# A change to a kernel

A Trainium2 kernel in Tile. Each change is traced through the code before it is run; then its result is given, and at the end why.

## The inputs

From the reference program:

~~~python
D_MODEL = 1024
BATCH = 1
SEQ = 1024
DEPTH = 1
EPS = 1e-6
ROPE_THETA = 500000.0
ROPE_FRACTION = 4
ROT_HEAD_DIM = 64
ROPE_DIM = ROT_HEAD_DIM // ROPE_FRACTION
Q_BLOCK = 128
MAX_POS_OFFSET = 2048
DA_HEADS = 4
DA_QK_DIM = 64
DA_V_DIM = 2 * DA_QK_DIM
DA_WIDTH = DA_HEADS * DA_V_DIM
DS_HEADS = 8
DS_KV_HEADS = 2
DS_HEAD_DIM = 64
DS_WIDTH = DS_HEADS * DS_HEAD_DIM
IDX_HEADS = 8
IDX_DIM = 64
TOPK_MAX = 256
MEM_TOKENS = 256
MEM_HEADS = 4
MEM_HEAD_DIM = 128
MEM_WIDTH = MEM_HEADS * MEM_HEAD_DIM
PEER_HEADS = 8
PEER_N_KEYS = 128
PEER_N_EXPERTS = PEER_N_KEYS * PEER_N_KEYS
PEER_QUERY_DIM = 128
PEER_HALF = PEER_QUERY_DIM // 2
PEER_TOPK = 16
PEER_CHUNK = 128
DA_Q_COLS = DA_HEADS * 2 * DA_QK_DIM
DA_K_COLS = DA_HEADS * 2 * DA_QK_DIM
DA_V_COLS = DA_WIDTH
DS_Q_COLS = DS_WIDTH
DS_K_COLS = DS_KV_HEADS * DS_HEAD_DIM
DS_V_COLS = DS_KV_HEADS * DS_HEAD_DIM
IX_Q_COLS = IDX_HEADS * IDX_DIM
IX_K_COLS = IDX_DIM
IX_W_COLS = IDX_HEADS
GATE_COLS = 2 * D_MODEL
def setup_inputs(seed: int = 0) -> dict:
    key = jax.random.key(seed)
    ks = jax.random.split(key, 24)
    f32 = jnp.float32
    def nrm(k, shape, scale):
        return jax.random.normal(k, shape, f32) * scale
    def gain(k, shape):
        return 1.0 + 0.02 * jax.random.normal(k, shape, f32)
    D = D_MODEL
    x = nrm(ks[0], (BATCH, SEQ, D), 1.0)
    mem = nrm(ks[1], (BATCH, MEM_TOKENS, D), 1.0)
    positions = jnp.arange(SEQ, dtype=jnp.int32)[None, :] + jax.random.randint(ks[2], (BATCH, 1), 0, MAX_POS_OFFSET, dtype=jnp.int32)
    return {
        "x": x,
        "mem": mem,
        "positions": positions,
        "norm_mix_g": gain(ks[3], (DEPTH, D)),
        "w_in": nrm(ks[4], (DEPTH, D, IN_COLS), D ** -0.5),
        "da_lambda": nrm(ks[5], (DEPTH, 4, DA_QK_DIM), 0.1),
        "da_subln_g": gain(ks[6], (DEPTH, DA_V_DIM)),
        "w_branch_a": nrm(ks[7], (DEPTH, DA_WIDTH, D), DA_WIDTH ** -0.5),
        "w_branch_b": nrm(ks[8], (DEPTH, DS_WIDTH, D), DS_WIDTH ** -0.5),
        "gate_bias": nrm(ks[9], (DEPTH, GATE_COLS), 0.02),
        "w_out": nrm(ks[10], (DEPTH, D, D), D ** -0.5),
        "norm_mem_g": gain(ks[11], (DEPTH, D)),
        "mem_kv_norm_g": gain(ks[12], (DEPTH, D)),
        "w_mem_q": nrm(ks[13], (DEPTH, D, MEM_WIDTH), D ** -0.5),
        "w_mem_kv": nrm(ks[14], (DEPTH, D, 2 * MEM_WIDTH), D ** -0.5),
        "w_mem_o": nrm(ks[15], (DEPTH, MEM_WIDTH, D), MEM_WIDTH ** -0.5),
        "norm_ffn_g": gain(ks[16], (DEPTH, D)),
        "peer_w_q": nrm(ks[17], (DEPTH, D, PEER_HEADS * PEER_QUERY_DIM), D ** -0.5),
        "peer_sub_keys": nrm(ks[18], (DEPTH, PEER_HEADS, 2, PEER_N_KEYS, PEER_HALF), PEER_HALF ** -0.5),
        "peer_u": nrm(ks[19], (DEPTH, PEER_N_EXPERTS, D), D ** -0.5),
        "peer_v": nrm(ks[20], (DEPTH, PEER_N_EXPERTS, D), PEER_TOPK ** -0.5),
        "final_norm_g": gain(ks[21], (D,)),
    }
def setup_inputs(seed=0):
    import zlib
    import numpy as np
    out = dict(_drawn_inputs(seed))
    spreads = {}
    factors = {'da_subln_g': 4.08,
     'gate_bias': 7.612,
     'norm_mem_g': 8.0,
     'mem_kv_norm_g': 7.699,
     'norm_ffn_g': 26.512,
     'final_norm_g': 7.565}
    for name, (base, spread) in spreads.items():
        noise = np.random.default_rng([zlib.crc32(name.encode()), seed]).standard_normal(out[name].shape)
        drawn = base * np.exp(spread * noise) if base else spread * noise
        out[name] = __import__('jax').numpy.asarray(drawn.astype(out[name].dtype))
    for name, factor in factors.items():
        out[name] = (out[name] * factor).astype(out[name].dtype)
    return out
~~~

## The kernel

This version passes the check below. Parts that the changes do not touch are left out, as marked.

~~~python
import math
from contextlib import ExitStack
import concourse.bass as bass
import concourse.tile as tile
from concourse import mybir
from concourse._compat import with_exitstack
from concourse.masks import make_identity
F32 = mybir.dt.float32
F32R = mybir.dt.float32r
I32 = mybir.dt.int32
U32 = mybir.dt.uint32
AF = mybir.ActivationFunctionType
OP = mybir.AluOpType
AX = mybir.AxisListType
PSUM = bass.MemoryType.PSUM
DRAM = bass.MemoryType.DRAM
P = 128
# ... lines 18 to 25 stand in the diff
TAKEN = -3.0e38
INV_FREQ = [500000.0 ** (-2.0 * i / 16.0) for i in range(8)]
C_DAQ, C_DAK, C_DAV, C_DSQ, C_DSK, C_IXQ, C_IXK, C_GATE = 0, 512, 1024, 1536, 2048, 2304, 2816, 2888
NSEL = 256
PH = 8
TOPK = 16
# ... lines 32 to 34 left out
class Pace:
    def __init__(self, tc):
        self.lanes, self.tc = {}, tc
    def add(self, lane, gen, each=None, lag=0):
        e = self.lanes.setdefault(lane, [[], 0.0])
        e[0].append((gen, each, lag))
# ... lines 41 to 61 left out
class K:
    def __init__(self, tc, a, out, dbg=None):
        self.tc, self.nc, self.a, self.out, self.dbg = tc, tc.nc, a, out, dbg
        self.pace = Pace(tc)
    def dump(self, name, ap):
        if self.dbg is not None and name in self.dbg:
            self.nc.sync.dma_start(self.dbg[name], ap)
    def pool(self, name, bufs=1, side=None, space=None):
# ... lines 70 to 77 left out
    def acc(self):
        return self.ps.tile([P, 512], F32, name="acc", bufs=self.abufs)
    def tps(self):
        return self.ps.tile([P, 512], F32, name="tps", bufs=2)
# ... lines 82 to 84 left out
    def whole(self, what, g):
        return (what, g) in WHOLE
    def parts(self, pool, shape, name, whole, bufs=1):
        if whole:
            return [pool.tile(shape, F32, name=f"{name}0", bufs=bufs)]
        return [pool.tile(shape, F32R, name=f"{name}{j}", bufs=bufs) for j in range(2)]
    def put(self, src, dst):
        if len(dst) == 1:
            self.nc.scalar.activation(dst[0], src, AF.Copy)
        else:
            self.split(src, dst[0], dst[1])
# ... lines 96 to 103 left out
    def rstd(self, x, width, junk, n=1):
        nc, sm = self.nc, self.sm
        ss = sm.tile([P, n], F32, name="ss")
        for j in range(n):
            nc.scalar.activation(junk[:, j * width:(j + 1) * width], x[:, j * width:(j + 1) * width], AF.Square,
                                 accum_out=ss[:, j:j + 1])
        v = sm.tile([P, n], F32, name="msq")
        nc.vector.tensor_scalar(v, ss, 1.0 / width, EPS, op0=OP.mult, op1=OP.add)
        r = sm.tile([P, n], F32, name="rstd")
        nc.gpsimd.tensor_tensor(r, v, self.mhalf[:, :n], op=OP.pow)
        return r
# ... lines 115 to 119 left out
        for half in range(2):
# ... lines 121 to 129 left out
    def wstream(self, segs, nk, width, whole):
        nc = self.nc
        for k in range(0, nk, 2):
            raw = self.wp.tile([P, 2, 512], F32, name="wraw", bufs=self.wraw)
            o = 0
            for src, c0, c in segs:
                nc.sync.dma_start(raw[:, :, o:o + c],
                                  src[k * P:(k + 2) * P, c0:c0 + c].rearrange("(k p) c -> p k c", p=P))
                o += c
            for j in range(2):
                if whole:
                    yield [raw[:, j]]
                    continue
# ... lines 143 to 149 stand in the diff
                l, r = pair(k, w, j)
                self.mm3(o[j][:, :n], l, r, k == 0, k == nk - 1)
            self.pace.tick(outs * (4 if whole else 3) * 0.216 * n / 512)
# ... lines 153 to 159 stand in the diff
                nc.sync.dma_start(raw, w[k * P:(k + 1) * P].rearrange("p (h c) -> p h c", h=2))
                for h in range(2):
                    x = [raw[:, h]]
                    if len(T) == 2:
                        x = self.parts(self.wp, [P, 512], "w", False, 4)
                        self.put(raw[:, h], x)
# ... lines 166 to 171 left out
    def by_token(self, T, width=512):
        return lambda k, w, j: ([t[:, k, j * P:(j + 1) * P] for t in T], [x[:, :width] for x in w])
    def by_column(self, T):
        return lambda k, w, j: ([x[:, j * P:(j + 1) * P] for x in w], [t[:, k] for t in T])
    def setup(self, ctx):
        nc, tc, a = self.nc, self.tc, self.a
        E = ctx.enter_context
        self.cp = E(self.pool("consts"))
        self.sm = E(self.pool("small", bufs=4))
# ... lines 181 to 193 left out
        half = 8
# ... lines 195 to 199 left out
        self.gb = cp.tile([P, 16], F32, name="gb")
        with self.pool("setup") as sp:
# ... lines 202 to 216 left out
            c1 = 6.28125
# ... lines 218 to 247 left out
    def scratch(self, shape, name):
        return self.dr.tile(shape, F32, name=name)
    def rope(self, dst, src, b, groups):
# ... lines 251 to 255 left out
        cb = self.cosb[:, b, :].rearrange("p (t d) -> p t d", t=2)[:, None].to_broadcast([P, groups, 2, 8])
        sb = self.sinb[:, b, :].rearrange("p (t d) -> p t d", t=2)[:, None].to_broadcast([P, groups, 2, 8])
        nc.vector.tensor_tensor(r1[:, :groups], sv, cb, op=OP.mult)
        nc.vector.tensor_tensor(r2[:, :groups], sv[:, :, ::-1, :], sb, op=OP.mult)
        nc.vector.tensor_tensor(dst.rearrange("p (g d) -> p g d", d=64)[:, :, :16].rearrange("p g (t d) -> p g t d", t=2),
# ... lines 261 to 267 stand in the diff
            self.pp = pp = E(self.pool("pp"))
            self.wp = E(self.pool("wP"))
            self.scr2 = (pp, "x", "h", X_BUFS[g], D)
            gm = self.gain(pp, a["norm_mix_g"], "gmix")
            for i, b in enumerate(blks):
                x = pp.tile([P, D], F32, name="x", bufs=X_BUFS[g])
                nc.sync.dma_start(x, a["x"][0, b * P:(b + 1) * P])
                h = pp.tile([P, D], F32, name="h", bufs=X_BUFS[g])
# ... lines 276 to 282 stand in the diff
                t = pp.tile([P, 512], F32, name="tok", bufs=3)
                nc.scalar.activation(t[:, :width], o[:, :width], AF.Copy)
                return t
            def transposed(src, n=4):
                t = self.tps()
                for j in range(n):
                    nc.tensor.transpose(t[:, j * P:(j + 1) * P], src[:, j * P:(j + 1) * P], self.ident)
# ... lines 290 to 335 left out
            def use_ixq(i, b, o):
# ... lines 337 to 343 left out
                for j in range(2):
                    r, o = slice(64 * j, 64 * j + 64), slice(64 - 64 * j, 128 - 64 * j)
# ... lines 346 to 353 stand in the diff
                nc.scalar.activation(hi, p, AF.Copy, scale=scale)
                nc.vector.scalar_tensor_tensor(lo, p, scale, hi.bitcast(F32), op0=OP.mult, op1=OP.subtract)
                for m in range(2):
                    for j, t in enumerate((hi, lo)):
                        d, t = dst(m, j), t[64 * m:64 * m + 64].bitcast(F32)
                        nc.sync.dma_start(d, t if d.ndim == 2 else t.rearrange("d (h c) -> d h c", h=4))
            def use_k(dst, scale, at):
# ... lines 361 to 366 left out
            def use_dsq(i, b, o):
                t = pp.tile([P, 512], F32, name="tok", bufs=3)
                nc.scalar.activation(t.rearrange("p (r g d) -> p g r d", r=4, g=2),
                                     o.rearrange("p (g r d) -> p g r d", g=2, r=4), AF.Copy)
                s = o.rearrange("p (g r d) -> p g r d", g=2, r=4)
                d = t.rearrange("p (r g d) -> p g r d", r=4, g=2)
                for gg in range(2):
                    self.rope_view(d[:, gg], s[:, gg], b, 4)
                spill(lambda m, j: self.dsq[i, :, m, j], transposed(t), -0.125)
# ... lines 376 to 383 stand in the diff
                self.setup_keys()
                self.memory_T(hp)
            project([(w_in, C_DAQ, 512)], 512, use_k(self.daq, 0.125, True))
            self.pace.add("fill", self.gates(g, hT), FILL_EACH[g], FILL_LAG)
            if g == 0:
                self.pace.add("fill", self.memory_kv(), FILL_EACH[g], FILL_LAG)
# ... lines 390 to 392 left out
    def fill(self, w, nk, c0, width, outs, operands, n, whole=False):
        nc, fp = self.nc, self.fp
        o = [self.fps.tile([P, 512], F32, name="fill", bufs=2) for _ in range(outs)]
        per = 512 // width
        for k in range(0, nk, 2 * per):
            raw = fp.tile([P, 2 * per, width], F32, name="fraw", bufs=2)
            nc.sync.dma_start(raw, w[k * P:(k + 2 * per) * P, c0:c0 + width].rearrange("(k p) c -> p k c", p=P))
            for i in range(0, 2 * per, per):
                x = [raw[:, i:i + per]]
                if not whole:
                    x = self.parts(fp, [P, per, width], "f", False, 2)
                    self.put(raw[:, i:i + per], x)
                for kk in range(per):
                    for j in range(outs):
                        l, r = operands(k + i + kk, [t[:, kk] for t in x], j)
                        self.mm3(o[j][:, :n], l, r, k + i + kk == 0, k + i + kk == nk - 1)
                    yield outs * (4 if whole else 3) * 0.216 * n / 512
        self.filled = o
    def by_col(self, T):
        return lambda k, x, j: ([t[:, j * P:(j + 1) * P] for t in x], [t[:, k] for t in T])
# ... lines 413 to 423 stand in the diff
        r1 = self.pp.tile([P, 8, 2, 8], F32, name="r1", bufs=1)
        r2 = self.pp.tile([P, 8, 2, 8], F32, name="r2", bufs=1)
        sv = s[:, :, :16].rearrange("p g (t d) -> p g t d", t=2)
        cb = self.cosb[:, b, :].rearrange("p (t d) -> p t d", t=2)[:, None].to_broadcast([P, groups, 2, 8])
        sb = self.sinb[:, b, :].rearrange("p (t d) -> p t d", t=2)[:, None].to_broadcast([P, groups, 2, 8])
# ... lines 429 to 432 left out
    def select(self, blks, pp):
        nc = self.nc
        nb = len(blks)
        sp = pp
# ... lines 437 to 488 left out
    def transpose_to(self, pool, src, kt0, n):
# ... lines 490 to 493 left out
        d = pool.tile([P, 512], F32, name="pT", bufs=3)
        nc.scalar.activation(d[:, :n * P], t[:, :n * P], AF.Copy)
        return d
    def chunks(self, n):
        if n <= 512:
            return [(0, n)]
# ... lines 500 to 506 stand in the diff
    def least(self, m, n):
# ... lines 508 to 510 left out
    def expo(self, e, parts, nm, scale):
        nc = self.nc
        z = self.sm.tile([P, 2], F32, name="z")
        for j, (c0, c, s) in enumerate(parts):
            nc.scalar.activation(e[:, c0:c0 + c], s, AF.Exp, bias=nm, scale=scale, accum_out=z[:, j:j + 1])
        if len(parts) == 2:
            nc.vector.tensor_tensor(z[:, 0:1], z[:, 0:1], z[:, 1:2], op=OP.add)
# ... lines 518 to 539 stand in the diff
                    for m in range(2):
                        e = tp.tile([P, SM], F32, name="row", bufs=NR)
                        parts = []
                        mx = self.sm.tile([P, 2], F32, name="mx")
                        for j, (c0, c) in enumerate(self.chunks(n)):
                            o = self.acc()
# ... lines 546 to 559 left out
                    nc.vector.scalar_tensor_tensor(es[0][:, :n], es[1][:, :n], cf, es[0][:, :n], op0=OP.mult, op1=OP.add)
                    for k0 in range(0, b + 1, 4):
                        kn = min(4, b + 1 - k0)
                        aT = self.transpose_to(tp, es[0], k0, kn)
                        for j in range(kn):
# ... lines 565 to 579 stand in the diff
                qs = self.twice(tp, self.dsq[i].rearrange("d g a c -> d (g a) c"), LD)
                po = self.ps.tile([P, 512], F32, name="po", bufs=1)
                rz = self.sm.tile([P, 8], F32, name="rz")
                for h in range(8):
                    gg, rr = divmod(h, 4)
                    e = tp.tile([P, SM], F32, name="row", bufs=NR)
                    mx = self.sm.tile([P, 2], F32, name="mx")
                    parts = []
                    for j, (c0, c) in enumerate(self.chunks(n)):
# ... lines 589 to 592 left out
                        nc.vector.tensor_tensor_reduce(out=e[:, c0:c0 + c], in0=o[:, :c], in1=self.W[b][:, c0:c0 + c],
                                                       scale=1.0, scalar=-TAKEN, op0=OP.add, op1=OP.min,
# ... lines 595 to 598 left out
                    for k0 in range(0, b + 1, 4):
                        kn = min(4, b + 1 - k0)
                        pT = self.transpose_to(tp, e, k0, kn)
                        for j in range(kn):
                            nc.tensor.matmul(po[:, h * 64:(h + 1) * 64], pT[:, j * P:(j + 1) * P],
                                             self.dsv[:, k0 + j, gg * 64:(gg + 1) * 64], start=(k0 + j == 0),
                                             stop=(k0 + j == b))
                    self.pace.tick(n / 512 * 0.87 + (b + 1) * 0.25)
                ob = tp.tile([P, 8, 64], F32, name="ot", bufs=2 - g)
                nc.vector.tensor_tensor(ob, po.rearrange("p (h d) -> p h d", h=8),
                                        rz[:, :, None].to_broadcast([P, 8, 64]), op=OP.mult)
                t = self.tps()
                obf = ob.rearrange("p h d -> p (h d)")
                for j in range(4):
                    nc.tensor.transpose(t[:, j * P:(j + 1) * P], obf[:, j * P:(j + 1) * P], self.ident)
                self.put(t.rearrange("p (k c) -> p k c", k=4), [x[:, 4:, i * P:(i + 1) * P] for x in oT])
            self.pace.drain("fill")
    def phase_G(self, g, oT, mT):
        nc, a = self.nc, self.a
        with ExitStack() as ctx:
            E = ctx.enter_context
            gp = E(self.pool("gp"))
            self.wp = E(self.pool("wG"))
            for half in range(2):
# ... lines 623 to 633 stand in the diff
                    nc.vector.tensor_tensor(m[0, j], m[0, j], m[1, j], op=OP.add)
                    nc.scalar.activation(mT[0][:, c], m[0, j], AF.Copy, scale=0.5)
                    if len(mT) == 1:
                        continue
                    nc.vector.scalar_tensor_tensor(mT[1][:, c], m[0, j], 0.5, mT[0][:, c].bitcast(F32), op0=OP.mult,
                                                   op1=OP.subtract)
    def add_to(self, x):
        def use(i, h, o):
            s = x[:, i, h * 512:(h + 1) * 512]
            self.nc.vector.tensor_tensor(s, s, o, op=OP.add)
        return use
    def phase_O(self, g, mT, x1):
        nc, a = self.nc, self.a
# ... lines 647 to 654 stand in the diff
        nc, a = self.nc, self.a
        T = [pool.tile([P, KD, 256], F32R, name=f"memT{j}") for j in range(2)]
        with self.pool("mem") as mp:
            g = self.gain(mp, a["mem_kv_norm_g"], "gkv")
            for i in range(2):
                x = mp.tile([P, D], F32, name="mem", bufs=2)
# ... lines 661 to 665 left out
    def memory_kv(self):
# ... lines 667 to 672 left out
                t = self.fp.tile([P, 512], F32, name="fout", bufs=2)
                nc.scalar.activation(t[:, :256], self.filled[j][:, :256], AF.Copy)
                nc.sync.dma_start(self.mkd[:, c + j], t[:, :256])
        yield from self.fill(w, KD, 512, 512, 2, lambda k, x, j: ([t[:, k, j * P:(j + 1) * P] for t in self.memT], x), 512)
        for i in range(2):
            t = self.fp.tile([P, 512], F32, name="fout", bufs=2)
            nc.scalar.activation(t, self.filled[i], AF.Copy)
            nc.sync.dma_start(self.mvd[i], t)
    def queries_M(self, g, x1, q, hp):
# ... lines 682 to 702 stand in the diff
            for i in range(2):
# ... lines 704 to 710 stand in the diff
                    nc.vector.reduce_max(mx, s[:, :256], axis=AX.X)
                    nm = self.sm.tile([P, 1], F32, name="nm")
                    nc.vector.tensor_scalar(nm, mx, -sc, None, op0=OP.mult)
                    e = mp.tile([P, 256], F32, name="em", bufs=3)
                    z = self.sm.tile([P, 1], F32, name="zm")
                    nc.scalar.activation(e, s[:, :256], AF.Exp, bias=nm, scale=sc, accum_out=z)
                    r = self.sm.tile([P, 1], F32, name="rm")
                    nc.vector.reciprocal(r, z)
# ... lines 719 to 734 stand in the diff
        nc, a = self.nc, self.a
        with ExitStack() as ctx:
            E = ctx.enter_context
            rp = E(self.pool("rp"))
            self.wp = E(self.pool("wR"))
# ... lines 740 to 777 stand in the diff
        self.rt = rt
# ... lines 779 to 803 left out
    def route(self, b, r):
# ... lines 805 to 807 left out
        for h2 in range(PH // 2):
            so = rt.tile([P, 512], F32, name="so", bufs=1)
# ... lines 810 to 852 left out
        fp = rt.tile([P, PH, TOPK], F32, name="fpos")
# ... lines 854 to 874 left out
    def setup_peer(self, ep):
        nc = self.nc
        self.ep = ep
    def rows(self):
        return self.ep.tile([P, D], F32, name="rows", bufs=R_BUFS)
    def slots(self, b, r):
        nc, ep = self.nc, self.ep
# ... lines 882 to 890 stand in the diff
        nc, a, ep = self.nc, self.a, self.ep
        ii = r["ii"]
        h3 = ep.tile([P, D], F32, name="h3s", bufs=1)
        nc.sync.dma_start(h3, self.h3[b])
        aa = r["aa"] = ep.tile([P, P], F32, name="aa", bufs=3)
# ... lines 896 to 902 left out
    def gathered_v(self, b, r):
        nc, a, ep = self.nc, self.a, self.ep
        w = ep.tile([P, P], F32, name="wexp", bufs=1)
        nc.scalar.activation(w, r["aa"], AF.Gelu)
        nc.vector.tensor_tensor(w, w, r["gg"], op=OP.mult)
# ... lines 908 to 921 left out
    def finish(self, b, o, tiles):
# ... lines 923 to 926 left out
        nc.vector.tensor_tensor(x, x, o, op=OP.add)
        self.norm(h, x, g)
# ... lines 929 to 941 stand in the diff
    def weights(self, blks):
        nc = self.nc
        n_tok = P * len(blks)
        self.Wd = self.scratch([P, P, n_tok], "Wd")
# ... lines 946 to 992 left out
                stores.append(store)
# ... lines 994 to 1009 stand in the diff
                raw = up.tile([P, D], F32, name="uraw", bufs=U_BUFS)
                self.last_load = nc.sync.dma_start(raw, U[e * P:(e + 1) * P]).ins
                uT = [up.tile([P, KD, P], F32R, name=f"uT{j}", bufs=2) for j in range(2)]
                for half in range(2):
# ... lines 1014 to 1020 left out
            def first(e):
                uT = load_u(e)
                o = self.acc()
                for k in range(KD):
                    self.mm3(o, [u[:, k] for u in uT], [x[:, k] for x in h3], k == 0, k == KD - 1)
                self.pace.tick(KD * 3 * 0.216 + 0.6)
                return o
# ... lines 1028 to 1034 stand in the diff
                    t = self.wb.tile([P, 512], F32, name="gelu", bufs=2)
                    nc.scalar.activation(t, o, AF.Gelu)
                    ga[e] = self.scratch([P, 512], f"ga{e}")
# ... lines 1038 to 1053 stand in the diff
                    else:
# ... lines 1055 to 1061 stand in the diff
            def second(gi, cs):
                vs = []
                for e in range(gi * G, gi * G + G):
                    vv = [sp.tile([P, D], F32R, name=f"v{j}", bufs=V_BUFS[j]) for j in range(2)]
                    raw = sp.tile([P, D], F32, name="vraw", bufs=V_BUFS[2])
# ... lines 1067 to 1073 stand in the diff
                        for j in range(G):
                            self.mm3(o, [c[:, i * P:(i + 1) * P] for c in cs[j]], [v[:, ds] for v in vs[j]], j == 0,
                                     j == G - 1)
                        if gi == 0:
                            nc.scalar.activation(accu[:, i, ds], o, AF.Copy)
# ... lines 1079 to 1092 left out
        self.ps = new.enter_context(self.pool(name, space=PSUM))
        self.abufs = abufs
        return new
    def run(self, ctx):
        self.W = {}
        self.gate, self.x2, self.h3, self.pq = {}, {}, {}, {}
# ... lines 1099 to 1103 left out
        self.dak = self.scratch([4, 2, 2, 64, S], "dak")
        self.dav = self.scratch([NB, P, 512], "dav")
        self.dsv = kv.tile([P, NB, P], F32, name="dsv")
# ... lines 1107 to 1135 stand in the diff
            self.queries_M(g, x1, q, hp)
            hpp.__exit__(None, None, None)
            with self.pool(f"rh{g}", side="right") as rh:
                self.phase_M(g, x1, q)
                qp.__exit__(None, None, None)
# ... lines 1141 to 1172 stand in the diff
        "peer_sub_keys", "peer_u", "peer_v", "final_norm_g"]
# ... lines 1174 to 1191 left out
~~~

## The check

Each version is built for the chip and then run in the instruction-level simulator with its race detector on. The run must end, and the outputs must be finite and agree with the reference within bounds. A version can fail by a data race, a semaphore race, a deadlock, NaN or inf, wrong values, a read of memory that it has not written, or a refusal by the build. The simulator fills memory that was never written with NaN and refuses most reads of bytes that still belong to an earlier tile. Tile gives a tile its slot at its first write; tiles of one tag take their slots in the order in which the code first writes them, while other ready work may be reordered; a deadlock over slots is found when the kernel is built. The race detector takes semaphore waits and drains, with what follows from them, as order. Queue order serves between TensorE's matmuls and transposes, except in the row-tile case below; on another engine it does not order a compute instruction's write after an earlier compute instruction's read, whatever the distance. It also counts as data races, when nothing orders them, two engines on one PSUM bank and 32-partition quadrant, reads included; two matmuls from different row tiles of one tiling mode into one bank and quadrant; and two Pool instructions in which different Q7 cores both read or both write the same 16 partitions, the cores being counted from each operand's start partition. A wait on an engine's compute instruction covers its earlier compute instructions. Most reads of SBUF or PSUM bytes last written under another tensor's name are refused, padding included.

## Change 1, to the kernel above

~~~diff
--- before.py
+++ after.py
@@ -18,8 +18,10 @@
 S = 1024
 D = 1024
 NB = S // P
-GB = 4
-GT = GB * P
+GROUPS = [[0, 1], [2, 3], [4, 5, 6, 7]]
+NG = 4
+ND = NB - NG
+DT = ND * P
 KD = D // P
 EPS = 1e-6
 NEG = -1.0e30
@@ -143,7 +145,7 @@
                 w = self.parts(self.wp, [P, 512], "w", False, 4)
                 self.put(raw[:, j, :width], [t[:, :width] for t in w])
                 yield w
-    def product(self, segs, nk, width, pair, n=512, outs=4, whole=False):
+    def product(self, segs, nk, width, pair, n, outs, whole=False):
         o = [self.acc() for _ in range(outs)]
         for k, w in enumerate(self.wstream(segs, nk, width, whole)):
             for j in range(outs):
@@ -153,7 +155,7 @@
         return o
     def by_pairs(self, w, nk, T, use):
         nc = self.nc
-        for p in range(0, GB, 2):
+        for p in range(0, self.GB, 2):
             o = [[self.acc() for _ in range(2)] for _ in range(2)]
             for k in range(nk):
                 raw = self.wp.tile([P, 2, 512], F32, name="wraw", bufs=2)
@@ -261,7 +263,7 @@
                                 r1[:, :groups], r2[:, :groups], op=OP.add)
     def phase_P(self, g, st, hp, hT):
         nc, a = self.nc, self.a
-        blks = range(g * GB, (g + 1) * GB)
+        blks = self.blks
         w_in = a["w_in"][0]
         with ExitStack() as ctx:
             E = ctx.enter_context
@@ -276,7 +278,7 @@
                 self.norm(h, x, gm)
                 self.to_T(h, hT, i * P)
             def project(segs, width, use):
-                o = self.product(segs, KD, width, self.by_token(hT, width), width, whole=len(hT) == 1)
+                o = self.product(segs, KD, width, self.by_token(hT, width), width, self.GB, len(hT) == 1)
                 for i, b in enumerate(blks):
                     use(i, b, o[i])
             def copy(o, width):
@@ -346,8 +348,10 @@
                     nc.scalar.activation(q[r, j], p[r], AF.Copy)
                     nc.vector.tensor_tensor(q[o, j], p[r], q[r, j].bitcast(F32), op=OP.subtract)
                 index(b)
-            project([(w_in, C_IXQ, 512)], 512, use_ixq)
-            self.pace.add("select", self.select([b for b in blks if b >= 2], st), SELECT_EACH[g])
+            chosen = [b for b in blks if b >= 2]
+            if chosen:
+                project([(w_in, C_IXQ, 512)], 512, use_ixq)
+                self.pace.add("select", self.select(chosen, st), SELECT_EACH[g])
             def spill(dst, p, scale):
                 hi = pp.tile([P, 512], F32R, name="qhi", bufs=2)
                 lo = pp.tile([P, 512], F32R, name="qlo", bufs=2)
@@ -376,8 +380,8 @@
             def use_dav(i, b, o):
                 t = copy(o, 512)
                 nc.sync.dma_start(self.dav[b], t)
-            self.daq = self.scratch([4, 2, 2, 64, GT], f"daq{g}")
-            self.dsq = self.scratch([GB, 64, 2, 2, 512], f"dsq{g}")
+            self.daq = self.scratch([4, 2, 2, 64, self.GT], f"daq{g}")
+            self.dsq = self.scratch([self.GB, 64, 2, 2, 512], f"dsq{g}")
             project([(w_in, C_DAK, 512)], 512, use_k(self.dak, 1.0, False))
             project([(w_in, C_DAV, 512)], 512, use_dav)
             if g == 0:
@@ -413,11 +417,11 @@
     def gates(self, g, hT):
         nc = self.nc
         for c in range(0, 16, 2):
-            yield from self.fill(self.a["w_in"][0], KD, C_GATE + c * P, 256, 2, self.by_col(hT), GT, len(hT) == 1)
+            yield from self.fill(self.a["w_in"][0], KD, C_GATE + c * P, 256, 2, self.by_col(hT), self.GT, len(hT) == 1)
             for j in range(2):
-                t = self.fp.tile([P, 512], F32, name="fout", bufs=2)
-                nc.scalar.activation(t, self.filled[j], AF.Tanh, bias=self.gb[:, c + j:c + j + 1], scale=0.5)
-                self.gate[g, c + j] = self.scratch([P, 512], f"G{g}_{c + j}")
+                t = self.fp.tile([P, 512], F32, name="fout", bufs=2)[:, :self.GT]
+                nc.scalar.activation(t, self.filled[j][:, :self.GT], AF.Tanh, bias=self.gb[:, c + j:c + j + 1], scale=0.5)
+                self.gate[g, c + j] = self.scratch([P, self.GT], f"G{g}_{c + j}")
                 nc.sync.dma_start(self.gate[g, c + j], t)
     def rope_view(self, d, s, b, groups):
         nc = self.nc
@@ -500,7 +504,7 @@
         c = -(-n // (2 * P)) * P
         return [(0, c), (c, n - c)]
     def twice(self, pool, src, bufs):
-        q = pool.tile([P, 4, 512], F32R, name="q", bufs=bufs)
+        q = pool.tile([P, 4, 512], F32R, name="q", bufs=bufs)[:, :, :src.shape[-1]]
         for r in range(2):
             self.nc.gpsimd.dma_start(q[64 * r:64 * r + 64], src)
         return q
@@ -518,22 +522,20 @@
         return z[:, 0:1]
     def phase_T(self, g, oT, hT):
         nc = self.nc
-        blks = list(range(g * GB, (g + 1) * GB))
+        blks = self.blks
         nk = blks[-1] + 1
         with ExitStack() as ctx:
             tp = ctx.enter_context(self.pool("tp"))
             SM, NR, LD = nk * P, ROWS_T[g], LOADS_T[g]
             self.scr2 = (tp, "row", "row", NR, SM)
-            if g:
-                self.u_each = U_EACH[1]
             for h in range(4):
                 ks = tp.tile([P, 2, SM], F32R, name="k", bufs=LD)
                 qs = self.twice(tp, self.daq[h].rearrange("m a d c -> d (m a) c"), LD)
                 nc.gpsimd.dma_start(ks, self.dak[h].rearrange("m a d c -> (a d) m c")[:, :, :SM])
                 V = tp.tile([P, nk, P], F32, name="V", bufs=LD)
                 nc.sync.dma_start(V, self.dav[:nk, :, h * P:(h + 1) * P].rearrange("b p c -> p b c"))
-                po = self.ps.tile([P, GB, P], F32, name="po", bufs=1)
-                r0 = self.sm.tile([P, GB], F32, name="r0")
+                po = self.ps.tile([P, self.GB, P], F32, name="po", bufs=1)
+                r0 = self.sm.tile([P, self.GB], F32, name="r0")
                 for i, b in enumerate(blks):
                     n = (b + 1) * P
                     es, zs = [], []
@@ -565,15 +567,15 @@
                             nc.tensor.matmul(po[:, i], aT[:, j * P:(j + 1) * P], V[:, k0 + j], start=(k0 + j == 0),
                                              stop=(k0 + j == b))
                     self.pace.tick(2 * n / 512 * 0.87 + (b + 1) * 0.3)
-                ot = tp.tile([P, GB, P], F32, name="ot", bufs=2 - g)
-                nc.vector.tensor_tensor(ot, po, r0[:, :, None].to_broadcast([P, GB, P]), op=OP.mult)
-                on = tp.tile([P, GB, P], F32, name="on", bufs=1)
-                rs = self.rstd(ot.rearrange("p b d -> p (b d)"), P, on.rearrange("p b d -> p (b d)"), GB)
+                ot = tp.tile([P, self.GB, P], F32, name="ot", bufs=2 - g)
+                nc.vector.tensor_tensor(ot, po, r0[:, :, None].to_broadcast([P, self.GB, P]), op=OP.mult)
+                on = tp.tile([P, self.GB, P], F32, name="on", bufs=1)
+                rs = self.rstd(ot.rearrange("p b d -> p (b d)"), P, on.rearrange("p b d -> p (b d)"), self.GB)
                 t = self.tps()
-                for i in range(GB):
+                for i in range(self.GB):
                     nc.vector.scalar_tensor_tensor(on[:, i], ot[:, i], rs[:, i:i + 1], self.sub_g, op0=OP.mult, op1=OP.mult)
                     nc.tensor.transpose(t[:, i * P:(i + 1) * P], on[:, i], self.ident)
-                self.put(t, [x[:, h] for x in oT])
+                self.put(t[:, :self.GT], [x[:, h] for x in oT])
             self.pace.drain("select")
             for i, b in enumerate(blks):
                 n = (b + 1) * P
@@ -623,11 +625,11 @@
                 m = {}
                 for br, name in enumerate(("w_branch_a", "w_branch_b")):
                     o = self.product([(a[name][0], half * 512, 512)], 4, 512, self.by_column([t[:, br * 4:br * 4 + 4] for t in oT]),
-                                     whole=len(oT) == 1)
+                                     self.GT, 4, len(oT) == 1)
                     for j in range(4):
-                        gt = gp.tile([P, 512], F32, name="gt", bufs=10)
+                        gt = gp.tile([P, self.GT], F32, name="gt", bufs=10)
                         nc.sync.dma_start(gt, self.gate[g, br * 8 + half * 4 + j])
-                        nc.vector.scalar_tensor_tensor(gt, gt, 1.0, o[j], op0=OP.add, op1=OP.mult)
+                        nc.vector.scalar_tensor_tensor(gt, gt, 1.0, o[j][:, :self.GT], op0=OP.add, op1=OP.mult)
                         m[br, j] = gt
                 for j in range(4):
                     c = half * 4 + j
@@ -647,8 +649,8 @@
         with ExitStack() as ctx:
             E = ctx.enter_context
             self.wp = E(self.pool("wO"))
-            for i in range(GB):
-                b = g * GB + i
+            for i in range(self.GB):
+                b = self.blks[i]
                 nc.sync.dma_start(x1[:, i], a["x"][0, b * P:(b + 1) * P])
             self.by_pairs(a["w_out"][0], KD, mT, self.add_to(x1))
     def memory_T(self, pool):
@@ -682,21 +684,21 @@
         nc, a = self.nc, self.a
         with self.pool("wM") as self.wp:
             gm = self.gain(hp, a["norm_mem_g"], "gm")
-            T = self.parts(hp, [P, KD, GT], "mhT", self.whole("Q", g))
-            for i in range(GB):
+            T = self.parts(hp, [P, KD, self.GT], "mhT", self.whole("Q", g))
+            for i in range(self.GB):
                 h = hp.tile([P, D], F32, name="h", bufs=H_BUFS[g])
                 self.norm(h, x1[:, i], gm)
                 self.to_T(h, T, i * P)
-            o = self.product([(a["w_mem_q"][0], 0, 512)], KD, 512, self.by_column(T), whole=len(T) == 1)
+            o = self.product([(a["w_mem_q"][0], 0, 512)], KD, 512, self.by_column(T), self.GT, 4, len(T) == 1)
             for h in range(4):
-                nc.scalar.activation(q[:, h], o[h], AF.Copy)
+                nc.scalar.activation(q[:, h], o[h][:, :self.GT], AF.Copy)
     def phase_M(self, g, x1, q):
         nc, a = self.nc, self.a
         sc = 128.0 ** -0.5
         with ExitStack() as ctx:
             mp = ctx.enter_context(self.pool("mq"))
             self.wp = ctx.enter_context(self.pool("wM2"))
-            oT = self.parts(mp, [P, 4, GT], "omT", self.whole("M", g))
+            oT = self.parts(mp, [P, 4, self.GT], "omT", self.whole("M", g))
             mk = mp.tile([P, 4, 256], F32, name="mk")
             nc.sync.dma_start(mk, self.mkd)
             mv = mp.tile([P, 2, 512], F32, name="mv")
@@ -704,7 +706,7 @@
                 nc.sync.dma_start(mv[:, i], self.mvd[i])
             for h in range(4):
                 pT = [self.tps() for _ in range(2)]
-                for i in range(GB):
+                for i in range(self.GB):
                     s = self.acc()
                     nc.tensor.matmul(s[:, :256], q[:, h, i * P:(i + 1) * P], mk[:, h], start=True, stop=True)
                     mx = self.sm.tile([P, 1], F32, name="mxm")
@@ -719,16 +721,16 @@
                     nc.vector.tensor_scalar(e, e, r, None, op0=OP.mult)
                     for m in range(2):
                         nc.tensor.transpose(pT[m][:, i * P:(i + 1) * P], e[:, m * P:(m + 1) * P], self.ident)
-                o = self.acc()
+                o = self.acc()[:, :self.GT]
                 for m in range(2):
-                    p = mp.tile([P, GT], F32, name="pTm", bufs=2)
-                    nc.scalar.activation(p, pT[m], AF.Copy)
+                    p = mp.tile([P, self.GT], F32, name="pTm", bufs=2)
+                    nc.scalar.activation(p, pT[m][:, :self.GT], AF.Copy)
                     nc.tensor.matmul(o, mv[:, m, h * P:(h + 1) * P], p, start=(m == 0), stop=(m == 1))
                 self.put(o, [t[:, h] for t in oT])
                 self.pace.tick(4.0)
             self.by_pairs(a["w_mem_o"][0], 4, oT, self.add_to(x1))
-            for i in range(GB):
-                b = g * GB + i
+            for i in range(self.GB):
+                b = self.blks[i]
                 self.x2[b] = self.scratch([P, D], f"x2_{b}")
                 nc.sync.dma_start(self.x2[b], x1[:, i])
     def phase_R(self, g, x1, rh):
@@ -740,38 +742,39 @@
             gf = self.gain(rh, a["norm_ffn_g"], "gf")
             keysT = rp.tile([P, PH, 256], F32, name="keysT")
             nc.sync.dma_start(keysT, self.keysT)
-            T = [rh.tile([P, KD, GT], F32R, name=f"fT{j}") for j in range(2)]
-            for i in range(GB):
-                b = g * GB + i
+            T = [rh.tile([P, KD, self.GT], F32R, name=f"fT{j}") for j in range(2)]
+            for i in range(self.GB):
+                b = self.blks[i]
                 h = rh.tile([P, D], F32, name="h3", bufs=H_BUFS[g])
                 self.norm(h, x1[:, i], gf)
-                if g == 0:
+                if b < NG:
                     self.h3[b] = self.scratch([P, D], f"h3_{b}")
                     nc.sync.dma_start(self.h3[b], h)
                 self.to_T(h, T, i * P)
-            if g == 1:
-                self.h3T = [self.scratch([P, KD, GT], f"h3Td{j}") for j in range(2)]
+            d = [b for b in self.blks if b >= NG]
+            if d:
+                c0, c1 = (d[0] - NG) * P, (d[-1] + 1 - NG) * P
                 for j in range(2):
-                    nc.sync.dma_start(self.h3T[j], T[j].bitcast(F32))
-            for b in range(g * GB, (g + 1) * GB):
+                    nc.sync.dma_start(self.h3T[j][:, :, c0:c1], T[j][:, :, self.GT - (c1 - c0):].bitcast(F32))
+            for b in self.blks:
                 self.pq[b] = [self.scratch([P, 512], f"pq{b}_{j}") for j in range(4)]
             for half in range(2):
-                po = self.product([(a["peer_w_q"][0], half * 512, 512)], KD, 512, self.by_column(T))
+                po = self.product([(a["peer_w_q"][0], half * 512, 512)], KD, 512, self.by_column(T), self.GT, 4)
                 for j in range(0, 4, 2):
                     h = half * 4 + j
                     qs = []
                     for hh in range(2):
-                        q = rp.tile([P, GT], F32, name="q", bufs=4)
-                        nc.scalar.activation(q, po[j + hh], AF.Copy)
+                        q = rp.tile([P, self.GT], F32, name="q", bufs=4)
+                        nc.scalar.activation(q, po[j + hh][:, :self.GT], AF.Copy)
                         qs.append(q)
-                    for i in range(GB):
+                    for i in range(self.GB):
                         o = self.acc()
                         for hh in range(2):
                             nc.tensor.matmul(o[:, hh * 256:(hh + 1) * 256], qs[hh][:, i * P:(i + 1) * P],
                                              keysT[:, h + hh], start=True, stop=True)
                         so = rp.tile([P, 512], F32, name="so", bufs=3)
                         nc.scalar.activation(so, o, AF.Copy)
-                        nc.sync.dma_start(self.pq[g * GB + i][h // 2], so)
+                        nc.sync.dma_start(self.pq[self.blks[i]][h // 2], so)
                     self.pace.tick(4 * 0.9)
     def setup_route(self, rt):
         nc = self.nc
@@ -882,9 +885,9 @@
         for _ in self.route(b, r):
             yield
         ids = r["ids"].rearrange("p h s -> p (h s)")
-        r["gg"] = ep.tile([P, P], F32, name="gg", bufs=GB)
+        r["gg"] = ep.tile([P, P], F32, name="gg", bufs=NG)
         nc.vector.tensor_copy(r["gg"], r["g"].rearrange("p h s -> p (h s)"))
-        r["ii"] = ep.tile([P, P], I32, name="ii", bufs=GB)
+        r["ii"] = ep.tile([P, P], I32, name="ii", bufs=NG)
         nc.vector.tensor_copy(r["ii"], ids)
         yield
     def gathered_u(self, b, r):
@@ -929,13 +932,18 @@
         nc.sync.dma_start(self.out[0, b * P:(b + 1) * P], h)
     def routes(self, blks):
         for b in blks:
+            while b not in self.scored:
+                yield 20.0
             yield from self.slots(b, self.rs[b])
             self.routed.add(b)
     def experts(self, routes):
         for what, b in ORDER:
             if what == "U":
                 while b not in self.routed:
-                    next(routes)
+                    if b in self.scored:
+                        next(routes)
+                    else:
+                        yield 20.0
                 yield from self.gathered_u(b, self.rs[b])
             else:
                 yield from self.gathered_v(b, self.rs[b])
@@ -994,16 +1002,16 @@
         while stores:
             stores.pop(0)()
             yield 3.0
-    def dense(self, g, early):
+    def dense(self, early):
         nc, a = self.nc, self.a
-        blks = list(range(g * GB, (g + 1) * GB))
+        blks = list(range(NG, NB))
         U, V = a["peer_u"][0], a["peer_v"][0]
         NE = P
         with ExitStack() as ctx:
             E = ctx.enter_context
             up = E(self.pool("up"))
             dp = E(self.pool("dp"))
-            h3 = [dp.tile([P, KD, GT], F32R, name=f"h3T{j}") for j in range(2)]
+            h3 = [dp.tile([P, KD, DT], F32R, name=f"h3T{j}") for j in range(2)]
             for j in range(2):
                 nc.gpsimd.dma_start(h3[j], self.h3T[j])
             def load_u(e):
@@ -1028,7 +1036,7 @@
             ga = {}
             with ExitStack() as c2:
                 self.wb = c2.enter_context(self.pool("wb"))
-                self.u_each = U_EACH[2]
+                self.u_each = U_EACH[-2]
                 self.pace.add("weights", self.weights(blks))
                 for e in range(early):
                     o = first(e)
@@ -1038,16 +1046,16 @@
                     nc.sync.dma_start(ga[e], t)
                 self.pace.drain("weights")
             self.route_ctx.close()
-            self.u_each = U_EACH[3]
+            self.u_each = U_EACH[-1]
             sp = E(self.pool("sp"))
-            accu = sp.tile([P, GB, D], F32, name="accu")
+            accu = sp.tile([P, ND, D], F32, name="accu")
             G = 4
             def group(gi):
                 cs = []
                 for e in range(gi * G, gi * G + G):
-                    w = sp.tile([P, GT], F32, name="wl", bufs=3)
+                    w = sp.tile([P, DT], F32, name="wl", bufs=3)
                     nc.sync.dma_start(w, self.Wd[e])
-                    c = sp.tile([P, GT], F32, name="c", bufs=2)
+                    c = sp.tile([P, DT], F32, name="c", bufs=2)
                     if e in ga:
                         nc.sync.dma_start(c, ga[e])
                         nc.vector.tensor_tensor(c, c, w, op=OP.mult)
@@ -1055,7 +1063,7 @@
                         o = first(e)
                         nc.scalar.activation(o, o, AF.Gelu)
                         nc.vector.tensor_tensor(c, o, w, op=OP.mult)
-                    ch = [sp.tile([P, GT], F32R, name=f"c{j}", bufs=7) for j in range(2)]
+                    ch = [sp.tile([P, DT], F32R, name=f"c{j}", bufs=7) for j in range(2)]
                     self.split(c, ch[0], ch[1])
                     cs.append(ch)
                 return cs
@@ -1067,7 +1075,7 @@
                     nc.sync.dma_start(raw, V[e * P:(e + 1) * P])
                     self.split(raw, vv[0], vv[1])
                     vs.append(vv)
-                for i in range(GB):
+                for i in range(ND):
                     for d in range(2):
                         ds = slice(d * 512, (d + 1) * 512)
                         o = self.ps.tile([P, 512], F32, name="out", bufs=2)
@@ -1107,29 +1115,34 @@
         self.ixw = kv.tile([P, NB, 8], F32, name="ixw")
         ixp = ExitStack()
         self.ixk = ixp.enter_context(self.pool("ix")).tile([P, 2, S], F32R, name="ixk")
-        for g in range(2):
+        self.scored = set()
+        self.h3T = [self.scratch([P, KD, DT], f"h3Td{j}") for j in range(2)]
+        for g, self.blks in enumerate(GROUPS):
+            self.GB, self.GT = len(self.blks), len(self.blks) * P
+            if g:
+                self.u_each = U_EACH[g]
             psum.close()
             with self.pool(f"hT{g}", side="right") as hp, self.pool(f"W{g}", side="right") as st, \
                     self.pool(f"fp{g}", side="right") as self.fp, self.pool(f"fill{g}", side="right", space=PSUM) as self.fps:
-                hT = self.parts(hp, [P, KD, GT], "hT", self.whole("P", g))
+                hT = self.parts(hp, [P, KD, self.GT], "hT", self.whole("P", g))
                 psum = self.psum_phase(None, f"psP{g}", 4)
                 self.phase_P(g, st, hp, hT)
-                if g:
+                if self.blks[-1] == NB - 1:
                     ixp.close()
                 op = self.pool(f"o{g}")
                 o = op.__enter__()
-                oT = self.parts(o, [P, 8, GT], "oT", self.whole("G", g))
+                oT = self.parts(o, [P, 8, self.GT], "oT", self.whole("G", g))
                 psum = self.psum_phase(psum, f"psT{g}", 3)
                 self.phase_T(g, oT, hT)
             psum = self.psum_phase(psum, f"psG{g}", 6)
             with self.pool(f"m{g}", side="right") as mp:
-                mT = self.parts(mp, [P, KD, GT], "mT", self.whole("O", g))
+                mT = self.parts(mp, [P, KD, self.GT], "mT", self.whole("O", g))
                 self.phase_G(g, oT, mT)
                 op.__exit__(None, None, None)
                 xp = self.pool(f"x{g}")
-                x1 = xp.__enter__().tile([P, GB, D], F32, name="x1")
+                x1 = xp.__enter__().tile([P, self.GB, D], F32, name="x1")
                 qp, hpp = self.pool(f"mqT{g}"), self.pool(f"mh{g}")
-                q = qp.__enter__().tile([P, 4, GT], F32, name="mqT")
+                q = qp.__enter__().tile([P, 4, self.GT], F32, name="mqT")
                 hp = hpp.__enter__()
                 self.phase_O(g, mT, x1)
             self.dump(f"x1_{g}", x1)
@@ -1141,32 +1154,33 @@
                 self.dump(f"x2_{g}", x1)
                 self.phase_R(g, x1, rh)
             xp.__exit__(None, None, None)
+            self.scored.update(self.blks)
             if g == 0:
                 self.setup_peer(ctx.enter_context(self.pool("peer", side="right")))
                 self.route_ctx = ExitStack()
                 self.setup_route(self.route_ctx.enter_context(self.pool("rt", side="right")))
-                self.rs, self.routed = {b: {} for b in range(GB)}, set()
-                routes = self.routes(range(GB))
+                self.rs, self.routed = {b: {} for b in range(NG)}, set()
+                routes = self.routes(range(NG))
                 self.u_each = U_EACH[0]
                 self.pace.add("routes", routes, ROUTE_EACH, ROUTE_LAG)
                 self.pace.add("experts", self.experts(routes), None, EXPERT_LAG)
         kvx.close()
         self.pace.drain("routes")
         psum = self.psum_phase(psum, "ps2", D_BUFS)
-        self.dense(1, EARLY)
+        self.dense(EARLY)
         self.pace.drain("experts")
         psum.close()
 EARLY = 48
 V_AHEAD, V_EACH = 0, 1.9
 ORDER = [("U", 0), ("V", 0), ("U", 1), ("V", 1), ("U", 2), ("V", 2), ("U", 3), ("V", 3)]
-ROWS_T, LOADS_T, FILL_EACH, FILL_LAG = (5, 4), (2, 2), (0.7, 2.4), 100
-H_BUFS, D_BUFS, R_BUFS = (4, 1), 4, 6
-X_BUFS = (3, 1)
-START_T = (0.0, 0.0)
-WHOLE = {("P", 1), ("G", 1), ("M", 1)}
+ROWS_T, LOADS_T, FILL_EACH, FILL_LAG = (5, 5, 4), (2, 2, 2), (0.35, 0.7, 2.4), 100
+H_BUFS, D_BUFS, R_BUFS = (2, 2, 1), 4, 6
+X_BUFS = (2, 1, 1)
+START_T = (0.0, 0.0, 0.0)
+WHOLE = {("P", 2), ("G", 2), ("M", 2)}
 U_BUFS, V_BUFS = 3, (4, 4, 3)
-SELECT_EACH = (5.0, 7.0)
-U_EACH, ROUTE_EACH = (2.0, 2.0, 2.0, 2.0), 3.0
+SELECT_EACH = (0.0, 2.5, 7.0)
+U_EACH, ROUTE_EACH = (2.0, 2.0, 2.0, 2.0, 2.0), 3.0
 ROUTE_LAG, EXPERT_LAG = 300, 3000
 _INS = ["x", "mem", "positions", "norm_mix_g", "w_in", "da_lambda", "da_subln_g", "w_branch_a", "w_branch_b", "gate_bias",
         "w_out", "norm_mem_g", "mem_kv_norm_g", "w_mem_q", "w_mem_kv", "w_mem_o", "norm_ffn_g", "peer_w_q",
~~~

### Trace

1. The hunks, in order.
- Constants: `GB`, `GT` are replaced by `GROUPS = [[0, 1], [2, 3], [4, 5, 6, 7]]`, `NG = 4`, `ND = 4`, `DT = 512`.
- `product`: `n` and `outs` lose their defaults (PSUM tag `acc`).
- `by_pairs`: loops to `self.GB`.
- `phase_P`: `blks = self.blks`; `project` passes `outs = self.GB`.
- The `C_IXQ` projection and the `select` lane run only if `chosen` is not empty.
- `daq`, `dsq` scratch sized by group.
- `gates`: `fout` and `filled` cut to `:self.GT`; gate scratch `[P, self.GT]`.
- `twice`: tag `q` cut to `src.shape[-1]`.
- `phase_T`: `po`, `r0`, `ot`, `on` sized by `self.GB`; `u_each` line removed; `put(t[:, :self.GT], ...)`. The lines with `bufs=2 - g` keep that expression.
- `phase_G`, `phase_O`, `queries_M`, `phase_M`: widths by group, `acc` and `tps` reads cut to `:self.GT`.
- `phase_R`: `h3` stored for `b < NG`; `h3T` written in columns `c0:c1`; `pq` indexed by `self.blks`.
- `slots`: `gg`, `ii` with `bufs=NG`.
- `routes`, `experts`: new test on `self.scored`.
- `dense`: `NG..NB`, `DT`, `ND`, `U_EACH[-2]`, `U_EACH[-1]`.
- `run`: three groups, `scored`, `h3T` allocated once, `ixp.close()` on the last group.
- Per-group tuples grow to three entries; `WHOLE` moves to group 2.

2. Group values. g=0: blocks 0,1, GB=2, GT=256. g=1: blocks 2,3, GB=2, GT=256. g=2: blocks 4..7, GB=4, GT=512. Every tuple indexed by g (`ROWS_T`, `LOADS_T`, `FILL_EACH`, `H_BUFS`, `X_BUFS`, `START_T`, `SELECT_EACH`) has three entries and `U_EACH` five, so no index runs out.

3. `product` callers. `project` passes `width, self.GB, len(hT) == 1`. For g=0 that gives two `acc` tiles, and `by_token` reads `t[:, k, j*P:(j+1)*P]` for j=0,1, columns 0..255 of a 256-wide `hT`. `use(i, b, o[i])` runs for i=0,1. The `by_column` callers pass `self.GT, 4`: the right operand `t[:, k]` is 256 wide and the output is `o[j][:, :256]`. Is anything read past column 256? `phase_G` reads `o[j][:, :self.GT]`, `queries_M` reads `o[h][:, :self.GT]`, `phase_R` reads `po[j + hh][:, :self.GT]`. Each read matches the written width. Callers in left-out lines cannot be seen.

4. `by_pairs`. `range(0, 2, 2)` gives p=0 only, covering i=0,1 of `x1` `[P, 2, D]`. For g=2, p=0,2. Its matmul lines 166 to 171 are left out.

5. The index path. g=0: `chosen` is empty, so no `select` lane is added, yet `phase_T` calls `self.pace.drain("select")`. The body of `drain` is left out. The line `in1=self.W[b][:, c0:c0 + c]` runs with b=0,1 at g=0; who fills `self.W[0]` and `self.W[1]` lies in left-out lines. g=1: `chosen = [2, 3]`, equal to `blks`, so `use_ixq` runs for both. `ixp.close()` fires when `self.blks[-1] == 7`, at g=2 only, so `ixk` lives through all three projections.

6. `gates`. `fill` writes `o[j][:, :n]` with `n = self.GT`; the Tanh reads `self.filled[j][:, :self.GT]` into the cut `fout`, and the DMA stores 256 columns into a `[P, 256]` scratch. `phase_G` loads the same shape into `gt`. The generator reads `self.GT` late; `self.pace.drain("fill")` ends `phase_T`, before `self.GT` is reassigned, so the value is the group's own.

7. `twice`. For `daq[h]` rearranged `d (m a) c` the source is `[64, 4, GT]`, and `q` is cut to 256 columns at g=0,1. For `dsq[i]` the last dim is 512, the whole tile. The DMA casts into float32r and is issued from `nc.gpsimd`; the Trainium skill's page "DMA: Bandwidth & Descriptors" allows a casting DMA on that queue only, so the operand is legal. The reads of `qs` are left out.

8. `phase_T`, first loop, g=0. `SM = 256`, `po` is `[P, 2, 128]`, padded to a bank. i=0: `start` and `stop` at k=0 into `po[:, 0]`. i=1: `start` at k=0, `stop` at k=1 into `po[:, 1]`. Does the second `start` damage block 0? The Trainium skill's page "PSUM — Partial Sum Buffer" states that the first matmul of a group clears the written bits of the bank and leaves the data; group 0 is finished by then, so its sums survive. The transposes fill `t[:, 0:256]`, and `put` reads `t[:, :self.GT]`. At g=1, `SM = 512`, `bufs = 2 - 1 = 1`.

9. Scratch use of `self.scr2 = (tp, "row", "row", NR, SM)`. `SM` is now 256 at g=0, smaller than any earlier value (512, 1024). Whether its user needs more than 256 columns is in left-out lines.

10. The buffer count of `ot`. The changed line reads `ot = tp.tile([P, self.GB, P], F32, name="ot", bufs=2 - g)`, and the unchanged one `ob = tp.tile([P, 8, 64], F32, name="ot", bufs=2 - g)`. With two groups g was 0 or 1, giving 2 or 1. The loop is now `enumerate(GROUPS)`, and `phase_T(g, oT, hT)` gets g=2 on the third trip: `2 - 2 = 0`. Could the pool's own count stand in? The argument is passed explicitly as 0, and `self.pool("tp")` has default `bufs=1`; no printed line replaces the 0. The tag is asked for zero slots while the tile is written by `tensor_tensor(ot, po, ...)` at h=0. A tile with no slot cannot be placed. The Trainium skill does not say how zero is treated, so the printed lines show an allocation request that cannot be met, reached unconditionally while the kernel is traced, in the third group at the first head.

11. `phase_M`. `pT[m][:, i*P:(i+1)*P]` is written for i<GB and read as `:self.GT`; `o` is cut likewise and `oT` `t[:, h]` has width GT. Shapes agree at 256 and 512.

12. `phase_R`. g=0,1: `h3[b]` stored for b=0..3, and `d` is empty. g=2: `d = [4..7]`, `c0, c1 = 0, 512`, source columns `512 - 512 = 0` onward, so all of `h3T[j]` is written before `dense` loads it.

13. Lanes. After g=0 `scored = {0, 1}`. `routes` yields 20.0 at b=2 until g=1 ends. `experts` calls `next(routes)` only for a scored block, so it never spins. `drain("routes")` comes after all groups. `pq[2]` is first read after its writes are traced.

14. Space. At g=1 the `peer` and `rt` pools now coexist with split operands (`WHOLE` names group 2 only), but at GT=256: `hT` is 2 × 8 × 256 × 4 = 16 KiB, equal to the whole 8 × 512 × 4 at g=2; rows are 5 × 2 KiB against 4 × 4 KiB. Group 1 is no larger than group 2 in these terms; the total cannot be formed.

15. Weighing. Shapes, slices and lane order close in steps 3, 6, 8, 11 to 13. The drain of an absent lane, `self.W[0]` and `scr2` stay unseen. The one fault on printed lines is `bufs=2 - g` at g=2, met on every schedule during the build, before simulation. The forecast is a refusal at that `tile()` call; a slot deadlock reported at build ranks second, and a pass would need zero to fall back to the pool's count.

Verdict before the run: the build refuses it (chance of passing: 20 in 100).

### Result

The version deadlocked.

~~~text
DeadlockException: Deadlock detected!
Tile ot_11673 (needed by I-11674, InstTensorTensor from kernel.py::571) is waiting for a slot of tag 'ot' (without tag= or offset=, a tile's tag is its name) of pool 'tp'.
Tile V_12418 (needed by I-12419, InstDMACopy from kernel.py::536) is waiting for a slot of tag 'V' (without tag= or offset=, a tile's tag is its name) of pool 'tp' (bufs=2); all of that tag's slots are held by V_11700, V_12063.
Tile acc_12073 (needed by I-12074, InstMatmult from kernel.py::549) is waiting for a slot of tag 'acc' (without tag= or offset=, a tile's tag is its name) of pool 'psT2' (bufs=3); all of that tag's slots are held by acc_11965, acc_11969, acc_12069.
Tile row_11963 (needed by I-11976, InstActivation from kernel.py::519) is waiting for a slot of tag 'row' (without tag= or offset=, a tile's tag is its name) of pool 'tp' (bufs=4); all of that tag's slots are held by row_11704, row_11782, row_11850, row_11947.
Tile q_12869 (needed by I-12870, InstDMACopy from kernel.py::509) is waiting for a slot of tag 'q' (without tag= or offset=, a tile's tag is its name) of pool 'tp' (bufs=2); all of that tag's slots are held by q_12059, q_12414.
If the tiles on a line above must be live at the same time, raise bufs= for their tag or give some of them another tag.
  line 1202, in kernel: with tile.TileContext(nc) as tc:
~~~

## Trying a fix

Step 10 found it: `bufs=2 - g` gives zero at g=2, and `ot_11673` in pool 'tp' waits at line 571 with no holder listed. The V, acc, row and q lines queue behind it. Both `ot` and `ob` share the tag, so both counts need a floor of one.

~~~diff
--- before.py
+++ after.py
@@ -568,5 +568,5 @@
                                              stop=(k0 + j == b))
                     self.pace.tick(2 * n / 512 * 0.87 + (b + 1) * 0.3)
-                ot = tp.tile([P, self.GB, P], F32, name="ot", bufs=2 - g)
+                ot = tp.tile([P, self.GB, P], F32, name="ot", bufs=max(1, 2 - g))
                 nc.vector.tensor_tensor(ot, po, r0[:, :, None].to_broadcast([P, self.GB, P]), op=OP.mult)
                 on = tp.tile([P, self.GB, P], F32, name="on", bufs=1)
@@ -607,5 +607,5 @@
                                              stop=(k0 + j == b))
                     self.pace.tick(n / 512 * 0.87 + (b + 1) * 0.25)
-                ob = tp.tile([P, 8, 64], F32, name="ot", bufs=2 - g)
+                ob = tp.tile([P, 8, 64], F32, name="ot", bufs=max(1, 2 - g))
                 nc.vector.tensor_tensor(ob, po.rearrange("p (h d) -> p h d", h=8),
                                         rz[:, :, None].to_broadcast([P, 8, 64]), op=OP.mult)
~~~

The counts become 2, 1 and 1, so the third group gets the single slot that the last group had before the change, and each `ot` is released after its last reader. The new risk is space: one slot of 2 KiB per partition in `tp` at g=2, where the old group 1 carried the same. Group totals and the left-out users of `scr2` and `self.W` could still hide a second fault, but the message names none of them. Chance of passing: 80 in 100.

The patched version passed the check.

The run confirms that a floor of one slot lets the third group's tiles be placed, and no second fault showed; the patched version was not run on a chip. The patch cures the fault for the check and adds no order beyond the change's own: the counts 2, 1, 1 keep what the expression gave at g=0 and g=1. The hunk on `ob` was not tested alone.

## Why change 1 failed

The deciding rule comes from the check's description: Tile gives a tile its slot at its first write, not at the `tile()` call. A write that needs a slot of a tag with none waits for ever, and that is a deadlock found at build. In the passing kernel g was only 0 or 1, so `2 - g` could not fall below one.

On a chip. The build stops while the instructions are being ordered, so no program exists and nothing reaches a chip.

The trace in hindsight. Step 10 found the expression, but step 15 misnamed the failure: "The forecast is a refusal at that `tile()` call; a slot deadlock reported at build ranks second". It assumed without checking that the call validates `bufs`. Step 10 holds, since the request for zero slots is made while the kernel is traced; but the call accepted the zero, and the first write then waited.

The printed check speaks for the second, since it puts the slot at the first write and finds a deadlock over slots at the build; it does not say whether `tile()` tests `bufs`, which only the run settled.

The open points of steps 5 and 9 (`drain("select")`, `self.W[0]`, `scr2`) stand unchanged in the patched version, so they did not fail the check.

To carry over. When a change adds trips to a group loop, evaluate every `bufs=` expression in the loop index at each new index.
